# A change to a kernel

A Trainium2 kernel in raw Bass. Each change is traced through the code before it is run; then its result is given, and at the end why.

## The inputs

From the reference program:

~~~python
D_MODEL = 1024
BATCH = 1
SEQ = 256
DEPTH = 2
GRID_W = 64
CTX_LEN = 256
CHUNK = 64
GLA_HEADS = 4
GLA_DK = 64
GLA_DV = 128
GLA_GATE_RANK = 16
GLA_GATE_TAU = 16.0
ATT_Q_HEADS = 8
ATT_KV_HEADS = 2
ATT_HEAD_DIM = 64
ATT_GROUP = ATT_Q_HEADS // ATT_KV_HEADS
ROPE_AXIS_DIM = ATT_HEAD_DIM // 2
ROPE_THETA = 10000.0
Q_BLOCK = 128
HGRN_HEADS = 8
HGRN_DF = 128
HGRN_DV = D_MODEL // HGRN_HEADS
D_FF = ((8 * D_MODEL + 3 * 256 - 1) // (3 * 256)) * 256
EVEN_SIZES = (GLA_HEADS * GLA_DK, GLA_HEADS * GLA_DK, GLA_HEADS * GLA_DV, GLA_HEADS * GLA_DV, 2 * GLA_GATE_RANK,
              ATT_Q_HEADS * ATT_HEAD_DIM, ATT_KV_HEADS * ATT_HEAD_DIM, ATT_KV_HEADS * ATT_HEAD_DIM)
ODD_SIZES = (HGRN_HEADS * HGRN_DF,) * 3 + (HGRN_HEADS * HGRN_DV,) * 2
EVEN_MIX = GLA_HEADS * GLA_DV + ATT_Q_HEADS * ATT_HEAD_DIM
ODD_MIX = HGRN_HEADS * HGRN_DV
N_EVEN = (DEPTH + 1) // 2
N_ODD = DEPTH // 2
EPS = 1e-6
ADA_CHUNKS = 6
H_A = 8
Q_LORA = 256
KV_LORA = 128
NOPE_DIM = 64
def setup_inputs(seed=0):
    out = dict(first_inputs(seed))
    for name, value in second_inputs(seed + 1).items():
        if name != "x":
            out[name + "_2"] = value
    return out
def setup_inputs(seed=0):
    import zlib
    import numpy as np
    out = dict(_drawn_inputs(seed))
    spreads = {}
    factors = {'norm_post_mix': 3.748,
     'norm_pre_ffn': 3.39,
     'norm_post_ffn': 4.23,
     'gla_b_gate': 8.0,
     'gla_out_norm': 5.585,
     'att_q_norm': 8.0,
     'att_k_norm': 8.0,
     'hgrn_lower_bounds': 8.0,
     'hgrn_out_norm': 6.597,
     'norm1_g_2': 8.0,
     'norm2_g_2': 6.705,
     'mla_q_norm_g_2': 8.0,
     'mla_w_uq_2': 4.082,
     'mla_kv_norm_g_2': 8.0,
     'mla_qn_g_2': 8.0,
     'mla_kn_g_2': 8.0,
     's5_a_re_f_2': 64.0,
     's5_a_im_f_2': 59.496,
     's5_b_re_f_2': 64.0,
     's5_b_im_f_2': 64.0,
     's5_c_re_f_2': 64.0,
     's5_c_im_f_2': 64.0,
     's5_log_dt_f_2': 64.0,
     's5_a_re_b_2': 64.0,
     's5_a_im_b_2': 59.832,
     's5_b_re_b_2': 64.0,
     's5_b_im_b_2': 64.0,
     's5_c_re_b_2': 64.0,
     's5_c_im_b_2': 64.0,
     's5_log_dt_b_2': 64.0}
    for name, (base, spread) in spreads.items():
        noise = np.random.default_rng([zlib.crc32(name.encode()), seed]).standard_normal(out[name].shape)
        drawn = base * np.exp(spread * noise) if base else spread * noise
        out[name] = jnp.asarray(drawn.astype(out[name].dtype))
    for name, factor in factors.items():
        out[name] = (out[name] * factor).astype(out[name].dtype)
    return out
~~~

## The kernel

This version passes the check below. Parts that the changes do not touch are left out, as marked.

~~~python
from contextlib import ExitStack
import itertools
import math
import numpy as np
import concourse.bass as bass
from concourse import mybir
F32 = mybir.dt.float32
F32R = mybir.dt.float32r
U8 = mybir.dt.uint8
ALU = mybir.AluOpType
ACT = mybir.ActivationFunctionType
AX = mybir.AxisListType
D = 1024
KT = 8
T = 512
TC = 256
# ... lines 17 to 19 left out
LEVELS = (64, 32, 16, 8, 4, 2, 1)
VEC = {}
def _vec_layout():
    at = 0
# ... lines 24 to 39 left out
    at = 0
# ... lines 41 to 47 left out
    early, at = at, stay
# ... lines 49 to 59 left out
    def then_inc(self, sem, step):
        return self
# ... lines 62 to 65 left out
        self.sems, self.n, self.at, self.bank, self.ends = {}, {}, {}, {}, {}
# ... lines 67 to 80 left out
    def __init__(self, p, name, e, core=None, stage="start"):
        self.p, self.E, self.name, self.e, self.stage = p, p.E, name, e, stage
        self.core = {"seen": {}, "table": None, "turn": {}, "free": {}, "frees": {}} if core is None else core
        self.kind = stage.split(".")[-1]
        self.own = None
    def on(self, stage):
        return type(self)(self.p, self.name, self.e, self.core, stage)
# ... lines 88 to 104 left out
        return self.p.ps[self.E.bank[key]] if key in self.E.bank else None
# ... lines 106 to 111 left out
        for (stage, _), (name, n) in list(self.E.ends.items()):
# ... lines 113 to 118 left out
    def mm(self, out, w, x, start, stop):
        if self.e is None:
            return BLANK
        return self.e.matmul(out, w, x, start=start, stop=stop, skip_group_check=True)
    def mm3(self, out, w, x, start, stop):
        for n, (i, j) in enumerate(((0, 1), (0, 0), (1, 0))):
            ins = self.mm(out, w[i], x[j], start and n == 0, stop and n == 2)
        return ins
# ... lines 127 to 130 left out
    def take(self, lo=0, hi=8):
        i = lo + self.core["turn"].get((lo, hi), 0) % (hi - lo)
        self.core["turn"][lo, hi] = self.core["turn"].get((lo, hi), 0) + 1
        self.vacant(i)
        return i, self.p.ps[i]
    def vacant(self, i):
        if i in self.core["free"]:
            stage, key = self.core["free"][i]
            self.wait_ge(*key, of=stage)
    def until(self, i, *key):
        self.core["free"][i] = (self.stage, key)
# ... lines 142 to 144 left out
    def mul(self, out, a, b):
        return self.tt(out, a, b, ALU.mult)
    def add(self, out, a, b):
        return self.tt(out, a, b, ALU.add)
    def sub(self, out, a, b):
        return self.tt(out, a, b, ALU.subtract)
    def ts(self, out, a, s1, op0, s2=None, op1=None):
        if self.e is None:
            return BLANK
        return self.e.tensor_scalar(out, a, s1, None, op0) if op1 is None else self.e.tensor_scalar(out, a, s1, s2, op0, op1)
    def stt(self, out, a, s, b, op0, op1):
        return BLANK if self.e is None else self.e.scalar_tensor_tensor(out=out, in0=a, scalar=s, in1=b, op0=op0, op1=op1)
    def copy(self, out, a):
        return BLANK if self.e is None else self.e.tensor_copy(out, a)
# ... lines 159 to 175 left out
    def act(self, out, a, func, scale=1.0, bias=0.0, accum=None):
        self.table(func)
        if self.e is None:
            return BLANK
        if accum is None:
            return self.e.activation(out, a, func, bias=bias, scale=scale)
        return self.e.activation(out, a, func, bias=bias, scale=scale, accum_out=accum)
    def copy(self, out, a, scale=None):
        if self.e is None:
            return BLANK
        return self.e.activation(out, a, ACT.Copy) if scale is None else self.e.activation(out, a, ACT.Copy, scale=scale)
# ... lines 187 to 195 left out
        for stage, key in self.core["frees"].get(i, ()):
            self.wait_ge(*key, of=stage)
    def slot_until(self, i, *keys):
        self.core["frees"][i] = keys
# ... lines 200 to 205 left out
def steps(gen, n):
    return itertools.islice(gen, n)
class Program:
    def __init__(self, nc, ctx, io):
        self.nc, self.ctx, self.io = nc, ctx, io
        self.E = Events(nc, ctx)
# ... lines 212 to 215 left out
        self.X = sb("X", [128, KT, T])
        self.H = sb("H", [128, KT, T])
# ... lines 218 to 221 left out
        self.RS = sb("RS", [128, T])
# ... lines 223 to 234 left out
        self.PS = ctx.enter_context(nc.psum_tensor("ps", [128, 8, 512], F32))
        self.ps = [self.PS[:, i, :] for i in range(8)]
# ... lines 237 to 241 left out
        a, _ = VEC[name]
        return self.vec[:, a + i:a + i + n]
    def c(self, name, n=None, p0=0, p1=128):
        a, w = CST[name]
        return self.cst[p0:p1, a:a + (w if n is None else n)]
    def eps(self, rows=128):
        return self.v("eps")[0:rows, 0:1]
    def hp(self, k, n):
        return self.HP[:, 0, k, 0:n], self.HP[:, 1, k, 0:n]
    def wp(self, x):
        return self.WP[:, x, 0, :], self.WP[:, x, 1, :]
# ... lines 253 to 266 left out
    def __init__(self, room, at=0, end=None):
        self.room, self.at, self.end = room, at, end
# ... lines 269 to 280 left out
        a, _ = VEC["c"]
        self.src = p.vec[:, a:a + 32]
    def sp(self, sp):
        p, io, sp = self.p, self.p.io, sp.on(self.name)
# ... lines 285 to 287 left out
    def act(self, act):
        act = act.on(self.name)
        act.wait_ge("vec")
        act.act(self.e, self.src, ACT.Exp, scale=-1.0).then_inc(*act.sig("exp"))
# ... lines 292 to 304 left out
    def pe(self, pe):
        pe.on(self.name).wait_ge("cst")
class Mods:
    def __init__(self, p, n, W, bias, blk, l, pre, post, pre2, post2, pause, bufs, more_bufs=None, kn=2):
        self.p, self.n, self.kn, self.nq = p, n, kn, 8 // kn
        self.W, self.blk, self.l, self.pause = p.io[W][l], blk, l, pause
        self.rows = ((0, 1, pre, 1.0), (1, 2, post, 0.0), (2, 4, pre2, 1.0), (2, 5, post2, 0.0))
        self.bias = VEC[bias][0] + 48 * l
        self.M, self.CO = p.MM[n % 2], p.COS[n % 2]
        self.loads = 3 * self.nq
        self.at = [bufs[g % len(bufs)] if g < 4 or more_bufs is None else more_bufs[g % len(more_bufs)] for g in range(self.loads)]
# ... lines 316 to 318 left out
        return tuple(self.name(r) for r in parts)
# ... lines 320 to 324 left out
        sp = sp.on(self.name(r))
# ... lines 326 to 331 left out
    def wait_co(self, e, j):
        e.wait_ge("co", of=self.name(self.rows[j][0]))
# ... lines 334 to 400 left out
    def dve(self, dve, parts=(0, 1, 2)):
        for r in parts:
            for _ in range(self.nq * (1 + self.pause) + 2):
                yield
            self.cols_dve(dve, r)
# ... lines 406 to 453 stand in the diff
            act.act(p.H[:, t, a:T], p.X[:, t, a:T], ACT.Square).then_inc(*act.sig("sq", t))
        if meanwhile is not None:
            meanwhile(act)
        act.wait_ge("sumsq")
        act.act(rs, p.ps[self.bank][:, 0:T - a], ACT.Ln, scale=1.0 / D, bias=p.eps()).then_inc(*act.sig("lnsum"))
        act.wait_ge()
        act.act(rs, rs, ACT.Exp, scale=-0.5).then_inc(*act.sig("rstd"))
    def act_shift(self, act, t):
        p, n0 = self.p, self.n0
        act.wait_ge("xn", t)
        for w, a, b in halves(n0):
            sc, sh = self.coeffs(t, w)
            i = act.act(p.H[:, t, a:b], p.H[:, t, a:b], ACT.Identity, scale=sc, bias=sh)
        i.then_inc(*act.sig("h", t))
    def dve(self, dve):
        self.dve_head(dve)
        for t in range(KT):
            self.dve_one(dve, t)
# ... lines 472 to 484 stand in the diff
        dve.wait_ge("xn", t)
        for w, a, b in halves(n0):
            sc, sh = self.coeffs(t, w)
            i = dve.ts(p.H[:, t, a:b], p.H[:, t, a:b], sc, ALU.mult, sh, ALU.add)
        i.then_inc(*dve.sig("h", t))
    def early_dve(self, dve):
        self.dve_head(dve)
# ... lines 492 to 505 stand in the diff
        self.mods.wait_co(act, self.j)
        for t in range(KT):
            if t == 0:
# ... lines 509 to 515 stand in the diff
                self.act_shift(act, t)
            self.act_part(act, t)
            if t == 1:
                pieces.norm_act(act, 2)
    def flow_dve(self, dve, pieces):
        p, n0 = self.p, self.n0
        pieces.norm_dve(dve, 0)
# ... lines 523 to 529 stand in the diff
                    sc, sh = self.coeffs(0, w)
                    i = dve.ts(p.H[:, 0, a:b], self.first[:, a - n0:b - n0], sc, ALU.mult, sh, ALU.add)
# ... lines 532 to 543 left out
class Resid:
    def __init__(self, p, name, down, src, n0, j, mods, sq):
        self.p, self.name, self.down, self.src, self.n0, self.j, self.mods, self.sq = p, name, down, src, n0, j, mods, sq
# ... lines 547 to 553 stand in the diff
        if banks is None:
            pe.core["free"][self.bank] = (self.name, ("y" if self.down.add else "gated", 0))
        pe.vacant(self.bank)
        for g, group in enumerate(self.groups):
            pe.wait_ge("added", group[-1])
            i = pe.mm(p.ps[self.bank][:, 0:n], p.c("ones"), self.sq[:, group[0], 0:n], g == 0, g == len(self.groups) - 1)
        i.then_inc(*pe.sig("sumsq"))
# ... lines 561 to 570 stand in the diff
        self.mods.wait_co(act, self.j)
        if self.down.add:
# ... lines 573 to 586 left out
    def act(self, act):
        p, n0, n, act = self.p, self.n0, T - self.n0, act.on(self.name)
        for t in range(KT):
            if self.down.add:
                act.wait_ge("y", t)
            else:
                act.wait_ge("sum", self.down.c, t, of=self.src)
# ... lines 594 to 599 stand in the diff
        act.wait_ge("lnsum")
        act.act(rs, rs, ACT.Exp, scale=-0.5).then_inc(*act.sig("rstd"))
# ... lines 602 to 608 stand in the diff
        dve.wait_ge("sq", t)
        if first != t:
            if t - first > 1:
                dve.wait_ge("added", t - 1)
            dve.add(self.sq[:, first, 0:n], self.sq[:, first, 0:n], self.sq[:, t, 0:n]).then_inc(*dve.sig("added", t))
    def block(self, e, t):
        p, n0, Y = self.p, self.n0, self.down.Y
        e.wait_ge("rstd")
        e.wait_ge("gated", t)
        e.mul(Y[:, t, :], Y[:, t, :], p.RS[:, n0:T]).then_inc(*e.sig("yn", t))
        e.wait_ge("yn", t)
        e.add(p.X[:, t, n0:T], p.X[:, t, n0:T], Y[:, t, :]).then_inc(*e.sig("x", t))
    def dve(self, dve):
# ... lines 622 to 625 left out
        for t in range(KT):
            if self.down.add:
                ps = dve.wait_ge("sum", self.down.c, t, of=self.src)[:, 0:n]
                dve.add(Y[:, t, :], ps, Y[:, t, :]).then_inc(*dve.sig("y", t))
            if t >= 2:
                self.add_up(dve, t - 2)
        self.add_up(dve, KT - 2)
# ... lines 633 to 644 stand in the diff
        self.last = [max(x for x, piece in enumerate(self.list) if piece[0] == n) for n in range(len(loads))]
    def sp(self, sp, beside=None, first=0):
        for n in range(first, len(self.loads)):
# ... lines 648 to 650 left out
    def load(self, sp, n):
        s, parts = self.slots[n], self.loads[n][1]
        sp.slot_free(s)
        for m, (view, src) in enumerate(parts):
            key = ("load", n) if m == len(parts) - 1 else ("load", n, m)
            sp.dma(view(self.p.slots[s]), src).then_inc(*sp.full(f"full_slot{s}", *key))
        sp.slot_until(s, (sp.stage, ("w", self.last[n])), *self.also.get(n, ()))
    def act_part(self, act, x):
        if x < len(self.list):
            n, c, _ = self.list[x]
            act.wait_ge("load", n)
            if x >= 4:
                act.wait_ge("used", x - 4)
            elif self.prior is not None:
                act.wait_ge("used", max(y for y in range(len(self.prior.list)) if y % 4 == x), of=self.prior.name)
            elif self.free is not None:
                self.free(act, x)
            act.copy(self.p.WP[:, x % 4, 0, :], self.p.slots[self.slots[n]][:, c:c + 1024]).then_inc(*act.sig("whi", x))
    def dve_part(self, dve, x):
        if x < len(self.list):
            n, c, _ = self.list[x]
            dve.wait_ge("whi", x)
            dve.sub(self.p.WP[:, x % 4, 1, :], self.p.slots[self.slots[n]][:, c:c + 1024], self.p.WP[:, x % 4, 0, :].bitcast(F32)).then_inc(*dve.sig("w", x))
# ... lines 674 to 682 left out
    def dve_first(self, dve):
        for x in range(3):
# ... lines 685 to 706 stand in the diff
        return 4096, [(part(i), W[128 * k:128 * k + 128, :]) for i, k in enumerate(ks)]
    return [load(order[0:4]), load(order[4:8])]
def four_pe(p, pe, pieces, x, n, u, cols):
    bs = []
    for k in range(KT):
# ... lines 712 to 715 left out
        pe.wait_ge("hp", k)
# ... lines 717 to 730 left out
def tokens4_pe(p, pe, pieces, u, small=None):
    bs = []
# ... lines 733 to 754 left out
def narrow_pe(p, pe, pieces, u, blocks):
    bs = []
    for k in range(KT):
# ... lines 758 to 762 left out
        for a, (kind, c0, m, at, _) in enumerate(blocks):
# ... lines 764 to 766 left out
            cut = [z[:, 512 * (k % 2) + c0:512 * (k % 2) + c0 + m] for z in w]
# ... lines 768 to 779 left out
class Small:
    K = 0
    def __init__(self, p, u, load, raw, z, keys, wide, values):
        self.p, self.u, self.load, self.raw, self.z, self.keys, self.wide, self.values = p, u, load, raw, z, keys, wide, values
# ... lines 784 to 812 left out
        b, ps = e.take()
# ... lines 814 to 817 left out
    def act(self, e):
        u = self.u
        ps = e.wait_ge("out", u, 0)
# ... lines 821 to 824 left out
        ps = e.wait_ge("out", u, 1)
        e.copy(self.wide, ps[:, :]).then_inc(*e.sig("taken", u, 1))
        ps = e.wait_ge("out", u, 2)
        e.copy(self.z, ps[:, :]).then_inc(*e.sig("taken", u, 2))
    def turned_act(self, e):
        ps = e.wait_ge("turned")
        e.copy(self.values.rearrange("p j x -> p (j x)"), ps[:, :]).then_inc(*e.sig("values"))
class Down:
    def __init__(self, p, c, kt, n, x, bufs, Y, add=False, last=False, resid=None, banks=None):
        self.p, self.c, self.kt, self.n, self.x, self.bufs, self.Y, self.add, self.last, self.resid = p, c, kt, n, x, bufs, Y, add, last, resid
        self.banks = banks
    def at(self, t):
# ... lines 837 to 848 stand in the diff
            elif first and t % 2 == 0:
                pe.vacant(self.banks[t // 2])
# ... lines 851 to 858 left out
        if last:
            pe.E.at[pe.stage, "used", y] = pe.E.at[pe.stage, "xused", c, k] = pe.E.at[pe.stage, "sum", c, KT - 1]
# ... lines 861 to 869 stand in the diff
            ready(act, k)
            if k >= nb:
# ... lines 872 to 874 left out
            act.copy(self.bufs[k % nb][0], self.x(k)).then_inc(*act.sig("xhi", self.c, k))
# ... lines 876 to 878 left out
    def act(self, act, ahead, ready, beside=()):
        beside = iter(beside)
        for k in range(self.kt):
            next(ahead)
            self.act_part(act, k + 3, ready)
            next(beside, None)
        self.end_act(act)
    def end_act(self, act):
        if not self.last and not self.resid:
            for t in range(1, KT, 2):
                ps = act.wait_ge("sum", self.c, t)
                act.copy(self.Y[:, t, :], ps[:, 0:self.n]).then_inc(*act.sig("y", self.c, t))
    def dve_part(self, dve, k):
        if k < self.kt:
            hi, lo = self.bufs[k % len(self.bufs)]
            dve.wait_ge("xhi", self.c, k)
            dve.sub(lo, self.x(k), hi.bitcast(F32)).then_inc(*dve.sig("xp", self.c, k))
# ... lines 896 to 905 stand in the diff
        if self.resid:
            n0, j, mods = self.resid
# ... lines 908 to 913 left out
        elif not self.last:
            for t in range(0, KT, 2):
                ps = dve.wait_ge("sum", self.c, t)
                dve.copy(self.Y[:, t, :], ps[:, 0:self.n]).then_inc(*dve.sig("y", self.c, t))
class OutProj:
    def __init__(self, p, n, W, MIX, n0, norm, mods, order, ready, prior=None, free=None, banks=None):
        self.p, self.name, self.n0, self.ready = p, f"{n}.out", n0, ready
        nt = T - n0
        self.pieces = Pieces(p, self.name, out_loads(W, order))
        self.pieces.prior, self.pieces.free = prior, free
        self.down = Down(p, 0, KT, nt, lambda k: MIX[:, order[k], :], [p.hp(k, nt) for k in range(KT)], p.room2(0, KT, nt),
                         last=norm, resid=None if norm else (n0, 1, mods), banks=banks)
        self.resid = Resid(p, f"{n}.res", self.down, self.name, n0, 1, mods, p.H) if norm else None
# ... lines 927 to 940 left out
    def row_pe(self, pe, k):
        ts = tuple(range(KT)) if k or self.down.banks else (3, 4, 5, 0, 1, 2, 6, 7)
        self.down.row_pe(pe.on(self.name), k, k, ts)
    def pe(self, pe, k0=0):
        for k in range(k0, KT):
            self.row_pe(pe, k)
        if self.resid:
            self.resid.pe(pe)
    def act(self, act, x0, k0):
        for k in range(KT):
            self.some_act(act, [k] if k >= x0 else [], [k] if k >= k0 else [])
        self.down.end_act(act.on(self.name))
        if self.resid:
            self.resid.act(act)
    def dve(self, dve, x0, k0):
        for k in range(KT):
            self.some_dve(dve, [k] if k >= x0 else [], [k] if k >= k0 else [])
        self.down.end_dve(dve.on(self.name))
        if self.resid:
            self.resid.dve(dve)
class Swiglu:
    def __init__(self, p, l, n0, x, mods, prep=None):
        self.p, self.name, self.x, self.n0, self.n, self.prep = p, f"ffn{l}.up", x, n0, T - n0, prep
        n, io = self.n, p.io
        self.cut = (0, 12, 22) if n0 == 0 else (0, 22)
# ... lines 966 to 971 left out
        def up_load(g):
            cols = slice(256 * g, 256 * g + 256)
            view = lambda s: s[:, :].rearrange("p (k u n) -> p u k n", u=2, k=KT)
            return 4096, [(lambda s, a=a: view(s)[:, a], io[name][l][:, cols].rearrange("(k p) n -> p k n", p=128))
                          for a, name in enumerate(("ffn_w_gate", "ffn_w_up"))]
# ... lines 977 to 983 stand in the diff
                      for c, (a, b) in enumerate(self.parts)]
        self.down = self.downs[-1]
        self.resid = Resid(p, f"ffn{l}.res", self.down, self.name, n0, 3, mods, self.G)
# ... lines 987 to 997 left out
    def pe(self, pe):
        p, n, e = self.p, self.n, pe.on(self.name)
        self.norm.pe(e)
        pieces = iter(range(len(self.pieces.list)))
# ... lines 1002 to 1008 stand in the diff
        self.norm.flow_act(e, self.pieces)
        ahead = self.pieces.act_ahead(e)
        for c, (a, b) in enumerate(self.parts):
            ready = lambda e, k, a=a: e.wait_ge("taken", (a + k) // 2, 2 * (k % 2) + 1)
            for g in range(a // 2, b // 2):
# ... lines 1014 to 1017 left out
                for m in range(2):
                    ps = e.wait_ge("out", g, 2 * m)
                    if g:
# ... lines 1021 to 1032 stand in the diff
        if self.prep:
            self.prep.begin_dve(dve, len(self.pieces.list))
        ahead = self.pieces.dve_ahead(e, self.prep)
        for c, (a, b) in enumerate(self.parts):
            for g in range(a // 2, b // 2):
                for _ in range(4):
                    next(ahead)
                if c and g == a // 2:
                    e.wait_ge("xhi", c - 1, self.downs[c - 1].kt - 1)
                if g == b // 2 - 1:
                    self.downs[c].begin_dve(e)
                for m in range(2):
# ... lines 1045 to 1051 stand in the diff
    def pool(self, pool):
        pass
class Squared:
    def __init__(self, p, l, n0, x, mods, prep=None):
        self.p, self.name, self.x, self.n0, self.n, self.prep = p, f"mlp{l}.up", x, n0, T - n0, prep
        n, io = self.n, p.io
        self.cut = (0, 16, 32) if n0 == 0 else (0, 32)
# ... lines 1059 to 1062 left out
        def up_load(g):
            view = lambda s: s[:, :].rearrange("p (k n) -> p k n", k=KT)
            return 4096, [(view, io["mlp_w1_2"][l][:, 512 * g:512 * g + 512].rearrange("(k p) n -> p k n", p=128))]
        self.parts = list(zip(self.cut, self.cut[1:]))
        loads = []
        for a, b in self.parts:
            loads += [up_load(g) for g in range(a // 4, b // 4)] + down_loads(io["mlp_w2_2"][l], a, b)
        self.pieces = Pieces(p, self.name, loads)
        self.norm = Norm(p, self.name, n0, 2, 3, mods, x, two=n0 == 0)
        self.downs = [Down(p, c, b - a, n, lambda k: self.G[:, k, :], [p.xp(i, n) for i in range(4)], None, resid=(n0, 3, mods))
                      for c, (a, b) in enumerate(self.parts)]
        self.down = self.downs[-1]
# ... lines 1075 to 1082 left out
    def pe(self, pe):
        p, n, e = self.p, self.n, pe.on(self.name)
        self.norm.pe(e)
        pieces = iter(range(len(self.pieces.list)))
        for c, (a, b) in enumerate(self.parts):
            for g in range(a // 4, b // 4):
                four_pe(p, e, pieces, lambda k: p.hp(k, n), n, g, lambda t, k: 512 * k + 128 * t)
            self.downs[c].pe(e, pieces)
    def act(self, act):
        n, e = self.n, act.on(self.name)
        self.norm.flow_act(e, self.pieces)
        ahead = self.pieces.act_ahead(e)
# ... lines 1095 to 1107 left out
    def dve(self, dve):
# ... lines 1109 to 1112 left out
        ahead = self.pieces.dve_ahead(e, self.prep)
# ... lines 1114 to 1121 left out
    def pool(self, pool):
        e = pool.on(self.name)
        self.norm.pool(e)
        for c, (a, b) in enumerate(self.parts):
            for f in range(a, b):
                x = self.G[:, f - a, :]
                e.wait_ge("taken", f // 4, f % 4)
                e.mul(x, x, x).then_inc(*e.sig("squared", f))
class Projections:
    FIRST = (0, 2, 4)
    def __init__(self, p, name, loads, mods, outs, x=None, context=None):
        self.p, self.name, self.outs, self.early = p, name, outs, x is None
        self.pieces = Pieces(p, name, loads)
        self.norm = Norm(p, name, 0, 0, 0, mods, x, context)
    def sp(self, sp, first=0):
# ... lines 1137 to 1148 stand in the diff
                small.pe(e, pieces)
            elif kind == "narrow":
# ... lines 1151 to 1156 stand in the diff
            for t in range(KT):
                if t % 2 == 1:
# ... lines 1159 to 1164 left out
        ahead = self.pieces.act_ahead(e)
        small = None
        for u, (kind, outs) in enumerate(self.outs):
# ... lines 1168 to 1184 left out
    def dve(self, e, beside=()):
# ... lines 1186 to 1196 left out
        beside = iter(beside)
# ... lines 1198 to 1200 left out
        for _ in beside:
            pass
class Levels:
    def __init__(self, p, tag, before, q, ks, F, c0, nc, scale, heads, bufs, lo, hi, ready):
        self.p, self.tag, self.before, self.q, self.ks, self.F, self.c0, self.nc = p, tag, before, q, ks, F, c0, nc
        self.scale, self.heads, self.bufs, self.lo, self.hi, self.ready = scale, heads, bufs, lo, hi, ready
# ... lines 1207 to 1219 left out
    def products_pe(self, pe, m):
        nc, tag = self.nc, self.tag
        E, U, V = self.bufs[m % 2]
        pe.wait_ge("U", tag, m)
        pe.wait_ge("V", tag, m)
        bs = [pe.take(self.lo, self.hi) for _ in self.heads]
# ... lines 1226 to 1233 left out
    def pe(self, pe):
        self.diagonal_pe(pe)
        for n in range(self.N + 2):
            if 1 <= n <= self.N:
                self.products_pe(pe, n - 1)
            yield
# ... lines 1240 to 1242 left out
        E = self.bufs[n % 2][0]
        act.wait_ge("split", self.tag, n)
        act.act(E, E, ACT.Exp, scale=self.scale).then_inc(*act.sig("E", self.tag, n))
    def act(self, act):
        for n in range(self.N + 2):
            if n < self.N:
                self.decay_act(act, n)
            yield
    def keys_pool(self, pool, m):
        tag, nc, c0, nz = self.tag, self.nc, self.c0, self.N
        E, U, V = self.bufs[m % 2]
# ... lines 1254 to 1290 left out
        E = self.bufs[n % 2][0]
# ... lines 1292 to 1305 left out
        E, U, V = self.bufs[m % 2]
# ... lines 1307 to 1330 left out
        self.p, self.tag, self.before, self.q, self.ks, self.F, self.q0, self.nq = p, tag, before, q, ks, F, q0, nq
        self.scale, self.W, self.Q, self.heads, self.chunks, self.lo, self.hi = scale, W, Q, heads, chunks, lo, hi
# ... lines 1333 to 1378 left out
        X = lambda s, j: self.W[2 + s][pb:pb + sz, j, :]
# ... lines 1380 to 1409 left out
        self.K, self.off = K, 0 if before is None else before.off + self.N
# ... lines 1411 to 1417 left out
        b, ps = pe.take(self.lo, self.hi)
# ... lines 1419 to 1425 left out
        tag, E = self.tag, self.buf(m)
        pe.wait_ge("E", tag, m)
        pe.wait_ge("V", tag, m)
        b, ps = pe.take(self.lo, self.hi)
# ... lines 1430 to 1435 left out
        E = self.buf(n)
# ... lines 1437 to 1440 left out
        L, E, F, K = LEVELS[n], self.buf(n), self.F, self.K
# ... lines 1442 to 1453 left out
        E = self.buf(m)
# ... lines 1455 to 1488 left out
    def __init__(self, p, tag, og, gain, dst, n, tmp, lo, hi=None):
        self.p, self.tag, self.og, self.gain, self.dst, self.n, self.tmp, self.lo, self.hi = p, tag, og, gain, dst, n, tmp, lo, hi
        self.sums = slice(0, n) if hi else slice(n, 2 * n)
    def pe(self, pe):
        pe.wait_ge("osq", self.tag)
        b, ps = pe.take(self.lo, self.hi) if self.hi else (self.lo, self.p.ps[self.lo])
        pe.mm(ps[:, self.sums], self.p.c("ones"), self.tmp[1], True, True).then_inc(*pe.sig("osum", self.tag, bank=b))
        if self.hi:
            pe.until(b, "oln", self.tag)
    def act(self, act, *key):
        self.square(act, *key)
        self.root(act)
# ... lines 1501 to 1509 left out
    def dve(self, dve, *key):
        ps = dve.wait_ge(*key)
        dve.wait_ge("or", self.tag)
        dve.mul(self.dst, ps[:, 0:self.n], self.tmp[0]).then_inc(*dve.sig("onorm", self.tag))
        dve.wait_ge()
        dve.stt(self.dst, self.dst, self.gain, self.og, ALU.mult, ALU.mult).then_inc(*dve.sig("o", self.tag))
# ... lines 1516 to 1519 left out
    def pe(self, pe):
        K = self.K
        pe.wait_ge("hsq", self.tag)
        b, ps = pe.take(self.lo, self.hi)
        pe.mm(ps[0:K, 0:self.n], self.p.c(self.mat, K, 0, K), self.sq[0:K], True, True).then_inc(*pe.sig("hsum", self.tag, bank=b))
        pe.until(b, "hln", self.tag)
# ... lines 1526 to 1533 left out
    def act(self, act):
        self.square(act)
        self.root(act)
    def dve(self, dve):
        dve.wait_ge("hr", self.tag)
        dve.stt(self.x, self.x, self.gain, self.r[0:self.K], ALU.mult, ALU.mult).then_inc(*dve.sig("hn", self.tag))
# ... lines 1540 to 1543 left out
    def pe(self, pe):
        K = self.K
        b, ps = pe.take(self.lo, self.hi)
        pe.mm(ps[0:K, 0:TC], self.p.c(self.mat, K, 0, K), self.x, True, True).then_inc(*pe.sig("rot", self.tag, bank=b))
        pe.until(b, "rsin", self.tag)
    def dve(self, dve):
        p, K, x = self.p, self.K, self.x
        ps = dve.wait_ge("rot", self.tag)
        dve.wait_ge()
        dve.mul(self.tmp[0:K], ps[0:K, 0:TC], p.c(self.sn, None, 0, K)).then_inc(*dve.sig("rsin", self.tag))
        dve.mul(x, x, p.c(self.cs, None, 0, K)).then_inc(*dve.sig())
        dve.wait_ge()
        dve.add(x, x, self.tmp[0:K]).then_inc(*dve.sig("roped", self.tag))
# ... lines 1557 to 1656 left out
class Even:
    LAG = 4
    def __init__(self, p, mods, next_mods, before, params):
        self.p, self.mods, self.more, self.before, self.params = p, mods, next_mods, before, params
        io = p.io
        W = io["even_w_in"][0]
# ... lines 1663 to 1978 left out
class Odd:
    def __init__(self, p, mods, next_mods, before):
        self.p, self.mods, self.more, self.before = p, mods, next_mods, before
        W = self.W = p.io["odd_w_in"][0]
# ... lines 1983 to 2271 left out
class Mla:
    LAG = 5
    def __init__(self, p, mods, next_mods, before):
        self.p, self.mods, self.more, self.before = p, mods, next_mods, before
        io = p.io
        W = io["w_in_2"][0]
# ... lines 2278 to 2677 left out
def at_once(gen):
    for _ in gen:
        pass
# ... lines 2681 to 2816 left out
    def steps(self, what):
        return 1 if what == "R0" else 3
# ... lines 2819 to 2879 left out
    def dve(self, x):
        while self.dve_done < self.due(x):
            self.dve_done += 1
            next(self.dve_work)
# ... lines 2884 to 2930 left out
class S5:
# ... lines 2932 to 2963 left out
    def glu_load(self, g):
        W = self.p.io["s5_w_glu_2"][0]
# ... lines 2966 to 3314 left out
    def pe(self, pe):
        self.start.pe(pe)
        self.norm.pe(pe.on(self.norm.stage))
        together(self.mods.pe(pe, (0,)))
    def act(self, act):
        self.start.act(act)
        self.params.act(act)
        act.on(Start.name).wait_ge("x")
        self.norm.head_act(act.on(self.norm.stage))
        together(self.mods.act(act, (0,)))
    def dve(self, dve):
        self.start.dve(dve)
        self.params.dve(dve)
        dve.on(Start.name).wait_ge("x")
        self.norm.early_dve(dve.on(self.norm.stage))
        together(self.mods.dve(dve, (0,)))
# ... lines 3331 to 3457 left out
def build(nc, shapes):
    io = {}
    for name, (shape, dt) in shapes.items():
        io[name] = nc.dram_tensor(name, shape, dt, kind="ExternalInput").ap()
    io["outX"] = nc.dram_tensor("outX", (128, KT, TC), F32, kind="ExternalOutput").ap()
# ... lines 3463 to 3465 left out
def program(nc, p):
    first = ("pre_mix", "post_mix", "pre_ffn", "post_ffn")
# ... lines 3468 to 3487 left out
    _, _, ffn0, odd, ffn1, mla, mlp0, s5, mlp1 = stages
    for prior, pieces in ((even.out.pieces, ffn0.pieces), (ffn0.pieces, odd.pieces), (odd.out.pieces, ffn1.pieces),
# ... lines 3490 to 3496 stand in the diff
        for stage in stages:
            stage.pe(pe)
# ... lines 3499 to 3533 left out
~~~

## The check

Each version is built for the chip and then run in the instruction-level simulator with its race detector on. The run must end, and the outputs must be finite and agree with the reference within bounds. A version can fail by a data race, a semaphore race, a deadlock, NaN or inf, wrong values, a read of memory that it has not written, or a refusal by the build. The simulator fills memory that was never written with NaN and refuses most reads of bytes that still belong to an earlier tile.

## Change 1, to the kernel above

~~~diff
--- before.py
+++ after.py
@@ -406,48 +406,80 @@
             yield
 class Norm:
     def __init__(self, p, stage, n0, j, shift, mods, x=None, context=None, two=False):
+        if context is not None:
+            n0 = TC
         self.p, self.stage, self.n0, self.j, self.shift, self.mods = p, stage, n0, j, shift, mods
+        self.off = 0 if context is None else TC
         self.x, self.bank = x, 6 if x is None else 0 if x[0] != "odd.res" else 3
         self.context, self.two = context, two
-        self.s0 = n0 if context is None else TC
+        self.s0 = n0
         self.first = p.room(11264, T)
     def coeffs(self, t, w):
         return self.mods.CO[:, self.j, w, t:t + 1], self.mods.M[:, 8 * self.shift + t, w:w + 1]
     def pe(self, pe):
+        for _ in self.sums_pe(pe):
+            pass
+    def sums_pe(self, pe):
         p, a = self.p, self.s0
         pe.vacant(self.bank)
         for t in range(1, KT, 2) if self.two else range(KT):
             pe.wait_ge("two" if self.two else "sq", t)
             at = t - 1 if self.two else t
             i = pe.mm(p.ps[self.bank][:, 0:T - a], p.c("ones"), p.H[:, at, a:T], at == 0, t == KT - 1)
-        i.then_inc(*pe.sig("sumsq"))
-        pe.until(self.bank, "lnsum")
+            if t == KT - 1:
+                i.then_inc(*pe.sig("sumsq"))
+                pe.until(self.bank, "lnsum")
+            yield
     def pool(self, pool):
         if self.two:
             for t in range(1, KT, 2):
                 pool.wait_ge("sq", t)
                 a, b = self.p.H[:, t - 1, self.n0:T], self.p.H[:, t, self.n0:T]
                 pool.add(a, a, b).then_inc(*pool.sig("two", t))
-    def context_act(self, act):
+    def context_act(self, act, last):
         p, act = self.p, act.on(self.stage)
         act.wait_ge(*self.context[1:], of=self.context[0])
         for t in range(KT):
             act.act(p.H[:, t, 0:TC], p.X[:, t, 0:TC], ACT.Square).then_inc(*act.sig("csq", t))
             yield
-    def context_pe(self, pe, ps):
+        yield
+        rs = p.RS[:, 0:TC]
+        act.wait_ge("csum")
+        act.act(rs, p.ps[0][:, TC:T], ACT.Ln, scale=1.0 / D, bias=p.eps()).then_inc(*act.sig("clnsum"))
+        act.wait_ge("clnsum")
+        act.act(rs, rs, ACT.Exp, scale=-0.5).then_inc(*act.sig("crstd"))
+        yield
+        act.wait_ge(*last[1:], of=last[0])
+        for t in range(KT):
+            act.wait_ge("ch", t)
+            act.copy(p.HP[:, 0, t, 0:TC], p.H[:, t, 0:TC]).then_inc(*act.sig("chi", t))
+            yield
+    def context_pe(self, pe):
         pe = pe.on(self.stage)
         for t in range(KT):
             pe.wait_ge("csq", t)
-            i = pe.mm(ps[:, TC:T], self.p.c("ones"), self.p.H[:, t, 0:TC], t == 0, t == KT - 1)
+            i = pe.mm(self.p.ps[0][:, TC:T], self.p.c("ones"), self.p.H[:, t, 0:TC], False, t == KT - 1)
         i.then_inc(*pe.sig("csum"))
-    def context_root(self, act, ps):
-        p, act = self.p, act.on(self.stage)
-        act.wait_ge("csum")
-        act.act(p.RS[:, 0:TC], ps[:, TC:T], ACT.Ln, scale=1.0 / D, bias=p.eps()).then_inc(*act.sig("clnsum"))
-        act.wait_ge("clnsum")
-        act.act(p.RS[:, 0:TC], p.RS[:, 0:TC], ACT.Exp, scale=-0.5).then_inc(*act.sig("crstd"))
+    def context_dve(self, dve):
+        p, dve = self.p, dve.on(self.stage)
+        for _ in range(10):
+            yield
+        self.mods.wait_co(dve, self.j)
+        dve.wait_ge("crstd")
+        for t in range(KT + 1):
+            if t < KT:
+                sc, sh = self.coeffs(t, 1)
+                h = p.H[:, t, 0:TC]
+                dve.mul(h, p.X[:, t, 0:TC], p.RS[:, 0:TC]).then_inc(*dve.sig("cxn", t))
+                dve.wait_ge("cxn", t)
+                dve.ts(h, h, sc, ALU.mult, sh, ALU.add).then_inc(*dve.sig("ch", t))
+            if t:
+                hp = p.HP[:, :, t - 1, 0:TC]
+                dve.wait_ge("chi", t - 1)
+                dve.sub(hp[:, 1], p.H[:, t - 1, 0:TC], hp[:, 0].bitcast(F32)).then_inc(*dve.sig("chp", t - 1))
+            yield
     def head_act(self, act, meanwhile=None):
-        p, a, rs = self.p, self.s0, self.p.RS[:, self.s0 - self.n0:T - self.n0]
+        p, a, rs = self.p, self.s0, self.p.RS[:, self.off:self.off + T - self.n0]
         for t in range(KT):
             if self.x is not None:
                 act.wait_ge(*self.x[1:], t, of=self.x[0])
@@ -472,13 +504,11 @@
             if t % 2 == 0:
                 self.dve_shift(dve, t)
     def dve_head(self, dve):
-        if self.context is not None:
-            dve.wait_ge("crstd")
         dve.wait_ge("sumsq")
         dve.wait_ge("rstd")
     def dve_one(self, dve, t):
-        p, n0, n = self.p, self.n0, T - self.n0
-        dve.mul(p.H[:, t, n0:T], p.X[:, t, n0:T], p.RS[:, 0:n]).then_inc(*dve.sig("xn", t))
+        p, n0, o, n = self.p, self.n0, self.off, T - self.n0
+        dve.mul(p.H[:, t, n0:T], p.X[:, t, n0:T], p.RS[:, o:o + n]).then_inc(*dve.sig("xn", t))
     def dve_shift(self, dve, t):
         p, n0 = self.p, self.n0
         self.mods.wait_co(dve, self.j)
@@ -492,14 +522,14 @@
         for t in range(KT):
             self.dve_one(dve, t)
     def act_part(self, act, k):
-        p, n0, n = self.p, self.n0, T - self.n0
+        p, n0, o, n = self.p, self.n0, self.off, T - self.n0
         act.wait_ge("h", k)
-        act.copy(p.HP[:, 0, k, 0:n], p.H[:, k, n0:T]).then_inc(*act.sig("hi", k))
+        act.copy(p.HP[:, 0, k, o:o + n], p.H[:, k, n0:T]).then_inc(*act.sig("hi", k))
     def dve_part(self, dve, k):
-        p, n0, n = self.p, self.n0, T - self.n0
+        p, n0, o, n = self.p, self.n0, self.off, T - self.n0
         dve.wait_ge("h", k)
         dve.wait_ge("hi", k)
-        dve.sub(p.HP[:, 1, k, 0:n], p.H[:, k, n0:T], p.HP[:, 0, k, 0:n].bitcast(F32)).then_inc(*dve.sig("hp", k))
+        dve.sub(p.HP[:, 1, k, o:o + n], p.H[:, k, n0:T], p.HP[:, 0, k, o:o + n].bitcast(F32)).then_inc(*dve.sig("hp", k))
     def flow_act(self, act, pieces):
         self.head_act(act, lambda e: pieces.norm_act(e, 0))
         pieces.norm_act(act, 1)
@@ -509,7 +539,7 @@
                 act.wait_ge("xn", 0)
                 for w, a, b in halves(self.n0):
                     sc, sh = self.coeffs(0, w)
-                    i = act.act(self.p.HP[:, 0, 0, a - self.n0:b - self.n0], self.first[:, a - self.n0:b - self.n0], ACT.Identity, scale=sc, bias=sh)
+                    i = act.act(self.p.HP[:, 0, 0, self.off + a - self.n0:self.off + b - self.n0], self.first[:, a - self.n0:b - self.n0], ACT.Identity, scale=sc, bias=sh)
                 i.then_inc(*act.sig("hi", 0))
                 continue
             if t % 2 == 1:
@@ -523,7 +553,7 @@
         self.dve_head(dve)
         for t in range(KT):
             if t == 0:
-                dve.mul(self.first[:, 0:T - n0], p.X[:, 0, n0:T], p.RS[:, 0:T - n0]).then_inc(*dve.sig("xn", 0))
+                dve.mul(self.first[:, 0:T - n0], p.X[:, 0, n0:T], p.RS[:, self.off:self.off + T - n0]).then_inc(*dve.sig("xn", 0))
                 self.mods.wait_co(dve, self.j)
                 dve.wait_ge("xn", 0)
                 for w, a, b in halves(n0):
@@ -547,7 +577,7 @@
         self.groups = ((0, 1), (2, 3), (4, 5), (6, 7)) if down.add else ((0, 1, 2, 3, 4, 5), (6, 7))
         self.bank = 0 if down.banks is None else 4
         self.late = 6 if n0 == 0 else 8
-        self.context = None
+        self.context = self.ahead = None
     def pe(self, pe):
         p, n, pe = self.p, T - self.n0, pe.on(self.name)
         banks = self.down.banks
@@ -561,10 +591,6 @@
         for t in range(KT):
             pe.until(t if banks is None else banks[t // 2], "y" if self.down.add else "gated", t)
         pe.until(self.bank, "lnsum")
-        if self.context is not None:
-            pe.vacant(self.bank)
-            self.context.context_pe(pe, p.ps[self.bank])
-            pe.core["free"][self.bank] = (self.context.stage, ("clnsum",))
     def src_of(self, t):
         return self.down.Y[:, t, :] if self.down.add else self.down.at(t)
     def gate_act(self, act, t):
@@ -594,6 +620,8 @@
             act.act(self.sq[:, t, 0:n], self.src_of(t), ACT.Square).then_inc(*act.sig("sq", t))
         for t in range(4, self.late):
             self.gate_act(act, t)
+        if self.context is not None:
+            self.ahead.act_part(act.on(self.ahead.name), 0)
         act.wait_ge("sumsq")
         rs = p.RS[:, n0:T]
         act.act(rs, p.ps[self.bank][:, 0:n], ACT.Ln, scale=1.0 / D, bias=p.eps()).then_inc(*act.sig("lnsum"))
@@ -602,7 +630,7 @@
         for t in range(self.late, KT):
             self.gate_act(act, t)
         if self.context is not None:
-            self.context.context_root(act, p.ps[self.bank])
+            self.ahead.act_part(act.on(self.ahead.name), 1)
     def add_up(self, dve, t):
         n = T - self.n0
         first = [g[0] for g in self.groups if t in g][0]
@@ -633,12 +661,16 @@
         self.add_up(dve, KT - 1)
         for t in range(gate, 4):
             self.gate_dve(dve, t)
+        if self.context is not None:
+            self.ahead.dve_part(dve.on(self.ahead.name), 0)
         for t in range(KT):
             self.block(dve, t)
+        if self.context is not None:
+            self.ahead.dve_part(dve.on(self.ahead.name), 1)
 class Pieces:
     def __init__(self, p, name, loads, slots=None):
         self.p, self.name, self.loads, self.list, self.prior, self.free = p, name, loads, [], None, None
-        self.begun, self.also = False, {}
+        self.begun, self.four, self.also = False, False, {}
         self.slots = [n % 2 for n in range(len(loads))] if slots is None else slots
         for n, (size, _) in enumerate(loads):
             self.list += [(n, c, c + 1024 >= size) for c in range(0, size, 1024)]
@@ -685,22 +717,24 @@
             self.dve_part(dve.on(self.name), x)
     def act_ahead(self, act):
         for x in range(len(self.list)):
-            self.act_part(act, x + 3)
+            if x or not self.four:
+                self.act_part(act, x + 3)
             yield x
     def dve_ahead(self, dve, beside=None):
         for x in range(len(self.list)):
-            self.dve_part(dve, x + 3)
+            if x or not self.four:
+                self.dve_part(dve, x + 3)
             if beside is not None:
                 beside.dve(x)
             yield x
 def block_load(W, c0):
     view = lambda s: s[:, :].rearrange("p (k n) -> p k n", k=KT)
     return 4096, [(view, W[:, c0:c0 + 512].rearrange("(k p) n -> p k n", p=128))]
-def down_loads(W, k0, k1):
+def down_loads(W, k0, k1, two=0):
     def load(a, kn):
         view = lambda s: s[:, 0:kn * D].rearrange("p (k n) -> p k n", k=kn)
         return kn * D, [(view, W[128 * a:128 * (a + kn), :].rearrange("(k p) n -> p k n", p=128))]
-    return [load(a, min(4, k1 - a)) for a in range(k0, k1, 4)]
+    return [load(a, min(4, k1 - two - a)) for a in range(k0, k1 - two, 4)] + ([load(k1 - two, two)] if two else [])
 def out_loads(W, order):
     def load(ks):
         part = lambda i: lambda s: s[:, 1024 * i:1024 * i + 1024]
@@ -837,12 +871,14 @@
         if self.banks is None:
             return self.p.ps[t][:, 0:self.n]
         return self.p.ps[self.banks[t // 2]][:, 256 * (t % 2):256 * (t % 2) + self.n]
-    def row_pe(self, pe, k, y, ts=tuple(range(KT))):
+    def row_pe(self, pe, k, y, ts=tuple(range(KT)), hold=None):
         p, c, last = self.p, self.c, k == self.kt - 1
         pe.wait_ge("w", y)
         pe.wait_ge("xp", c, k)
         w = p.wp(y % 4)
         for t in ts:
+            if hold is not None and t == 0:
+                pe.wait_ge("clnsum", of=hold.stage)
             at, x, first = self.at(t), self.bufs[k % len(self.bufs)], k == 0
             if first and self.banks is None:
                 pe.vacant(t)
@@ -861,9 +897,12 @@
         else:
             i.then_inc(*pe.sig("used", y))
             pe.E.at[pe.stage, "xused", c, k] = pe.E.at[pe.stage, "used", y]
-    def pe(self, pe, pieces):
+    def pe(self, pe, pieces, amid=None):
         for k in range(self.kt):
-            self.row_pe(pe, k, next(pieces))
+            hold = amid if k == 10 else None
+            self.row_pe(pe, k, next(pieces), tuple(range(KT)) if hold is None else (1, 2, 3, 4, 5, 6, 7, 0), hold)
+            if amid is not None and k == 9:
+                amid.context_pe(pe)
     def act_part(self, act, k, ready):
         if k < self.kt:
             nb = len(self.bufs)
@@ -896,10 +935,12 @@
     def begin_dve(self, dve):
         for k in range(3):
             self.dve_part(dve, k)
-    def dve(self, dve, ahead):
+    def dve(self, dve, ahead, beside=()):
+        beside = iter(beside)
         for k in range(self.kt):
             next(ahead)
             self.dve_part(dve, k + 3)
+            next(beside, None)
         self.end_dve(dve)
     def end_dve(self, dve):
         p = self.p
@@ -977,7 +1018,7 @@
         self.parts = list(zip(self.cut, self.cut[1:]))
         loads = []
         for a, b in self.parts:
-            loads += [up_load(g) for g in range(a // 2, b // 2)] + down_loads(io["ffn_w_down"][l], a, b)
+            loads += [up_load(g) for g in range(a // 2, b // 2)] + down_loads(io["ffn_w_down"][l], a, b, 2 if n0 else 0)
         self.pieces = Pieces(p, self.name, loads)
         self.norm = Norm(p, self.name, n0, 2, 3, mods, x)
         self.downs = [Down(p, c, b - a, n, lambda k: self.G[:, k, :], [p.xp(i, n) for i in range(4)], Y, c > 0, c == len(self.parts) - 1)
@@ -1002,7 +1043,7 @@
         for c, (a, b) in enumerate(self.parts):
             for g in range(a // 2, b // 2):
                 four_pe(p, e, pieces, lambda k: p.hp(k, n), n, g, lambda t, k: 512 * k + 256 * (t % 2) + 128 * (t // 2))
-            self.downs[c].pe(e, pieces)
+            self.downs[c].pe(e, pieces, self.resid.context if self.down.c == c else None)
         self.resid.pe(pe)
     def act(self, act):
         n, e = self.n, act.on(self.name)
@@ -1021,12 +1062,15 @@
                         e.wait_ge("taken", g - 1, 2 * m + 1)
                     e.act(self.tmp[m], ps[:, 0:n], ACT.Silu).then_inc(*e.sig("taken", g, 2 * m))
             self.downs[c].act(e, ahead, ready, self.end_act(act) if self.down.c == c else ())
+            if self.resid.context is not None:
+                for x in (2, 3):
+                    self.resid.ahead.act_part(act.on(self.resid.ahead.name), x)
         self.resid.act(act)
     def end_act(self, act):
         act.table(ACT.Ln)
         yield
         if self.resid.context is not None:
-            yield from self.resid.context.context_act(act)
+            yield from self.resid.context.context_act(act, (self.name, "out", self.cut[-1] // 2 - 1, 3))
     def dve(self, dve):
         n, e = self.n, dve.on(self.name)
         self.norm.flow_dve(e, self.pieces)
@@ -1045,7 +1089,10 @@
                     e.wait_ge("taken", g, 2 * m)
                     ps = e.wait_ge("out", g, 2 * m + 1)
                     e.mul(self.G[:, 2 * g + m - a, :], ps[:, 0:n], self.tmp[m]).then_inc(*e.sig("taken", g, 2 * m + 1))
-            self.downs[c].dve(e, ahead)
+            self.downs[c].dve(e, ahead, self.resid.context.context_dve(dve) if self.resid.context is not None else ())
+        if self.resid.context is not None:
+            for x in (2, 3):
+                self.resid.ahead.dve_part(dve.on(self.resid.ahead.name), x)
         if self.prep:
             self.prep.dve(None)
         self.resid.dve(dve)
@@ -1137,12 +1184,14 @@
         self.pieces.sp(sp.on(self.name), None, first)
     def pe(self, e):
         p = self.p
-        if not self.early:
+        if not self.early and self.norm.context is None:
             self.norm.pe(e)
         pieces = iter(range(len(self.pieces.list)))
         small = None
         for u, (kind, outs) in enumerate(self.outs):
-            if kind == "tokens":
+            if u == 0 and self.norm.context is not None:
+                self.context_first_pe(e, pieces)
+            elif kind == "tokens":
                 tokens4_pe(p, e, pieces, u, small)
             elif kind == "small":
                 small = outs
@@ -1151,6 +1200,36 @@
                 narrow_pe(p, e, pieces, u, outs)
             else:
                 four_pe(p, e, pieces, lambda k: p.hp(k, T), T, u, lambda a, k: 512 * k + 128 * a)
+    def context_first_pe(self, e, pieces):
+        p = self.p
+        if e.core["turn"].get((0, 8), 0) % 8 != 4:
+            e.core["turn"][0, 8] = 4
+        bs = [e.take() for _ in range(4)]
+        ws = [p.wp(next(pieces)) for _ in range(4)]
+        sums = self.norm.sums_pe(e)
+        for n, (y, k) in enumerate((y, 2 * y + z) for y in (2, 3, 0, 1) for z in range(2)):
+            e.wait_ge("w", y)
+            e.wait_ge("chp", k)
+            for a, (_, ps) in enumerate(bs):
+                c = 512 * (k % 2) + 128 * a
+                e.mm3(ps[:, 0:TC], [z[:, c:c + 128] for z in ws[y]], p.hp(k, TC), n == 0, False)
+            for _ in steps(sums, {5: 4, 6: 3}.get(n, 0)):
+                pass
+        at_once(sums)
+        for k in range(KT):
+            y = k // 2
+            e.wait_ge("hp", k)
+            for a, (b, ps) in enumerate(bs):
+                c = 512 * (k % 2) + 128 * a
+                x = [p.HP[:, z, k, TC:T] for z in range(2)]
+                i = e.mm3(ps[:, TC:T], [z[:, c:c + 128] for z in ws[y]], x, False, k == KT - 1)
+                if k == KT - 1:
+                    i.then_inc(*e.sig("out", 0, a, bank=b))
+                    e.until(b, "taken", 0, a)
+            if k == KT - 1:
+                e.E.at[e.stage, "used", y] = e.E.at[e.stage, "out", 0, 3]
+            elif k % 2 == 1:
+                i.then_inc(*e.sig("used", y))
     def act(self, e):
         if self.early:
             self.norm.mods.wait_co(e, self.norm.j)
@@ -3490,7 +3569,8 @@
                           (ffn1.pieces, mla.proj.pieces), (mla.out.pieces, mlp0.pieces), (s5.pieces, mlp1.pieces)):
         pieces.prior = prior
     s5.then, mlp1.pieces.begun = mlp1.pieces, True
-    ffn1.resid.context = mla.proj.norm
+    ffn1.resid.context, ffn1.resid.ahead = mla.proj.norm, mla.proj.pieces
+    mla.proj.pieces.begun = mla.proj.pieces.four = True
     ffn1.meanwhile = mla.early_sp
     def tensor_program(e):
         pe = Pe(p, "pe", e)
~~~

### Trace

**Step 1. The diff, hunk by hunk.**
- `Norm.__init__`: a norm with a context takes `n0 = TC` and `off = TC`. `first` is unchanged.
- `sums_pe`: the sum matmuls become a generator.
- `context_act`, `context_pe`, `context_dve`: the context half's sum (in `ps[0][:, TC:T]`), root, shift into `H[:, t, 0:TC]`, and split into `HP[:, :, t, 0:TC]` move into ffn1's down. New keys are `cxn`, `ch`, `chi`, `chp`.
- `head_act`, `dve_one`, `act_part`, `dve_part`, `flow_*`: `RS` and `HP` shift by `off`.
- `Resid`: the context work goes; mla weight pieces 0 and 1 are split there.
- `Pieces`: flag `four`. `down_loads`: `two`.
- `Down`: `hold` and `amid` around rows 9 and 10; `beside` on DVE.
- `Swiglu`: passes these on and splits pieces 2 and 3 after the down.
- `Projections`: `context_first_pe`, banks 4 to 7.
- `program`: `ahead`, `begun`, `four`.

**Step 2. Sum in bank 0 without `start`.** Every context matmul passes `False`. Does it add onto old bytes? ffn1 has one part, `(0, 22)`, and `at(0)` is `ps[0][:, 0:256]`. Row 0's opening matmul on that bank starts the group (the flag's line is left out, but the accumulation needs it). The Trainium skill's PSUM page says a starting matmul clears the bits of the whole 2 KiB bank in the written quadrants, not only its own columns. Nothing writes columns 256:512 before `context_pe`, so t=0 overwrites and t=1..7 add. No later start hits bank 0 until `Resid.pe`, which comes after row 10.

**Step 3. Bank conflict on that sum.** ACT reads `p.ps[0][:, TC:T]` after `csum`. PE then runs row 10 as (1,2,3,4,5,6,7,0), with `pe.wait_ge("clnsum", of=hold.stage)` before t=0. Only banks 1 to 7 are written during the read. The row's `used` rides on the last `i`, here t=0, so it still covers all eight matmuls.

**Step 4. Lockstep of the generators.** ACT: k=0 table, k=1..8 `csq` 0..7, k=9 empty, k=10 `clnsum` and `crstd`, k=11..18 `chi` 0..7. DVE: k=0..9 idle, k=10 `ch` 0, k=11 `ch` 1 then `chp` 0, k=18 `chp` 7. With kt=22, both finish.
- Does ACT at k=10 block PE? It wants `csum`, needing row 9 and `csq` 7, both issued earlier. Its own `xhi` 13 needs `xused` 9, signalled before `context_pe`.
- PE row 10 needs `clnsum` for t=0; ACT reaches it with nothing from row 10.
- DVE k=11 waits `chi` 0, from ACT k=11, which waits `ch` 0 from DVE k=10. ACT k=12 wants `ch` 1, which DVE issues before its wait on `chi` 0. There is no cycle.

**Step 5. HP overwritten while ffn1 still reads it?** ffn1's up reads `p.hp(k, 256)`, the same columns 0:256. `act.wait_ge(*last[1:], of=last[0])` is `("out", 10, 3)`, the end of the last up group. DVE's half waits on `chi`. The down's operands are `p.xp`; `begin_dve` fills them while the last up group may still read HP, so they do not share those columns.

**Step 6. H and RS.** The DVE `mul` into `H[:, t, 0:TC]` follows `crstd`, hence `csum`, hence PE's reads of the squares. ffn1's own norm used `RS[:, 0:256]` (`off` 0); its DVE readers precede the up matmuls, which precede `csum`. `Resid` uses `RS[:, 256:512]`, and the mla norm now uses `RS[:, 256:512]` too, as `s0 - n0 = 256` gave before. Its Ln waits on sums over every new X, so the blocks have already read RS.

**Step 7. Loads.** With `two=2`: range(0, 20, 4) gives five loads of 4 rows, then `load(20, 2)`. The old range(0, 22, 4) gave five of 4 and one of 2. The list is the same, 44 + 22 = 66 pieces.

**Step 8. Early mla pieces.** Piece x waits on `used` of the last ffn1 piece with y%4 == x: 64, 65, 62, 63 for x = 0..3. So 2 and 3 wait on rows 18 and 19, 0 and 1 on rows 20 and 21. ACT order is 2, 3, squares and gates, 0, root, 1. DVE order is 2, 3, y work, 0, blocks, 1. DVE's wait for `whi` 0 needs ACT's squares and gates, whose DVE inputs come earlier; the blocks need `rstd`, which ACT issues after piece 0 without DVE's block. Piece 1 needs `whi` 1 only. Are they split twice? `act_ahead` and `dve_ahead` skip x=0, that is piece 3. `norm_act` and `norm_dve` are left out; `begun` already serves mlp1 on that path. When SP issues mla's load 0 is also left out.

**Step 9. First mla unit, PE.** `turn` is forced to 4, so `take` gives 4, 5, 6, 7; `vacant` waits for `gated` 4..7. Order of k: 4,5,6,7,0,1,2,3. At n=5, sums t=0..3 wait for `sq` 0..3, which need `x` from blocks 0..3. At n=6, `w` 1 comes after the blocks on DVE. Neither depends on later PE work. n=6 takes t=4..6 and `at_once` takes t=7 with `sumsq`. The sums sit in bank 0, first waiting for ffn1.res `lnsum`.

**Step 10. Accumulation in banks 4 to 7.** n=0 starts at columns 0:256 and clears the bank's bits; columns 256:512 are first written with `False` at k=0, so they overwrite. Each half then adds eight k, three products each. The context half never gets `stop`, but that flag has no hardware effect by the same PSUM page, and `mm` passes `skip_group_check=True`. `out` is placed on the last k=7 matmul of each bank, after all its writes, and matmuls complete in program order.

**Step 11. `used` in the first unit.** k=1,3,5 signal `used` 0,1,2, and y=3 maps to `("out", 0, 3)`. These are the second, final reads of each WP slot. ACT's piece 4 waits `used` 0, needing only `hp` 0 and 1 from the flow. Piece 7 comes at x=4, after the unit. Nothing circles.

**Step 12. Remaining reads.** Later units read HP over 0:T; PE has waited `chp` 0..7 and `hp` 0..7. Removing DVE's `crstd` wait from `dve_head` is matched by the one in `context_dve`. `coeffs(t, 1)` for the context half depends on `halves`, left out; likewise the moment the mla mods' `co` is signalled, now awaited at ffn1's k=10. Neither is shown wrong.

**Step 13. Weighing.** The riskiest access is ACT's Ln of bank 0 amid an open down group; `pe.wait_ge("clnsum", of=hold.stage)` with t=0 moved last closes it, and row 0's start makes the sum right. Residual risk lies in unseen load order, `co` timing and `begun` handling. The forecast is a pass.

Verdict before the run: it passes the check (chance of passing: 82 in 100).

### Result

The version failed with a data race.

~~~text
RaceCondition: Single-core race (core 0)
WRITE(sb_slot0) without proper synchronization with prior op READ(sb_slot0) which is Activation instruction #973, but this WRITE is only synchronized with Activation instructions through #960. The current op is SDMA packets on HWDGE queue of SP (qSPDynamicHW) engines 0,1,2,3,4,5,6,7,8,9,10,11,12,13,14,15 (#197 on engine 0).
Prior Instruction I-2816 : ACT Activation out=[dt.float32r@sb_WP_set:[[8192, 128], [1, 1024]]] in=[dt.float32@sb_slot0_set:[[4096, 128], [1, 1024]], 0, 1, 0] func=ActivationFunctionType.Copy  update:S[in_act]++1
Current Instruction I-395 :  SP DMACopy wait:S[in_dve]>=134 out=[dt.float32@sb_slot0_set:[[4096, 128], [512, 8], [1, 512]]] in=[dt.float32@w_in_2_set+928:[[2464, 128], [315392, 8], [1, 512]]] queue=qSPDynamicHW mode=Copy oob_is_err=True cce_op=AluOpType.bypass single_packet=False ant_dge_precooked=True  update:S[full_slot0]+=16
~~~

## Trying a fix

The DMA on SP loads a 512-column block of `w_in_2` into `sb_slot0` after `in_dve` reaches 134. ACT #973 still reads that slot's first 1024 columns into the `WP` buffer of piece 0, while the DMA is ordered only after ACT #960. `load` frees a slot with `("w", self.last[n])`, so mla's load 0 is freed by `w` 3. That was enough while pieces ran 0, 1, 2, 3. The added `for x in (2, 3)` loops split 2 and 3 first; `Resid` splits 0 and 1 later. Eight squares, four gates and piece 0 after #960 give #973, so #960 is likely piece 3's copy. The repair must free load 0 on DVE's last split, `w` 1, which follows 2, 3 and 0. The release key in `load` is the one place that names it; reordering splits would undo the change.

~~~diff
--- before.py
+++ after.py
@@ -687,5 +687,6 @@
             key = ("load", n) if m == len(parts) - 1 else ("load", n, m)
             sp.dma(view(self.p.slots[s]), src).then_inc(*sp.full(f"full_slot{s}", *key))
-        sp.slot_until(s, (sp.stage, ("w", self.last[n])), *self.also.get(n, ()))
+        end = 1 if self.four and n == 0 else self.last[n]
+        sp.slot_until(s, (sp.stage, ("w", end)), *self.also.get(n, ()))
     def act_part(self, act, x):
         if x < len(self.list):
~~~

DVE signals `w` 1 after its own reads of pieces 2, 3, 0 and 1, and each of those waited for ACT's copy of the same piece, so all eight reads precede the reload. SP now waits longer, until the blocks of ffn1.res are issued; those should need no later load, though the order on SP stands in left-out lines. Only mla's pieces carry `four`. A hidden fault in the omitted `begun` path or in mla's buffers is the main remaining risk. Chance of passing: 85 in 100.

The patched version passed the check.

The run confirms that holding the refill of mla's slot until `w` 1 removes the race; the patched version was not run on a chip. The patch cures the fault and leaves the rest of the change as it was; only the refill of that slot is held until a later event. "the one place that names it" is too strong: `*self.also.get(n, ())` in the same call could carry a further key for load 0. That the splits and blocks before `w` 1 need no load which SP issues after this wait rested on left-out lines; the passing run bears it out.

## Why change 1 failed

A slot may be refilled only after its last read on every engine, and one DVE event can stand for all of them only if it is ordered after all of them, as the `w` of the piece split last is. `act_part` and `dve_part` both read the slot, and the Trainium skill's TensorE page calls both engines strict FIFO. Before the change the pieces were likely split in rising order, so the highest index was also the last read. A chip would be exposed too: the DMA can replace weights not yet split, giving wrong values (not run).

The trace in hindsight. The forecast was wrong. Step 8 wrote down the decisive fact, "ACT order is 2, 3, squares and gates, 0, root, 1", but tested it only for deadlock, for reuse of the `WP` buffers and for pieces split twice. It never asked who reuses the source, `self.p.slots[self.slots[n]]`. On loads it asked only when load 0 arrives, not when its slot is refilled.

No step visited the `slot_until` call, printed in `Pieces.load`. The tacit assumption was that the highest-numbered piece is still the last one read.

Step 13 consequently ranked bank 0's Ln as the riskiest access, although Steps 2 and 3 had closed it. The recounts of loads in Step 7, of `used` 62 to 65 in Step 8 and of the generator trips in Step 4 hold.

To carry over. When a change reorders the pieces read from a shared load slot, check that the event releasing the slot is still ordered after every read of that slot on every engine; the event of the piece with the highest index need not be.
